# A change to a kernel

A Trainium2 kernel in Tile. Each change is traced through the code before it is run; then its result is given, and at the end why.

## The inputs

From the reference program:

~~~python
D_MODEL = 1024
BATCH = 1
SEQ = 256
DEPTH = 1
GRID_W = 64
CTX_LEN = 256
HEAD_DIM = 64
EPS = 1e-6
A_WIDTH = D_MODEL // 4
A_HEADS = A_WIDTH // HEAD_DIM
A_CHUNK = 128
B_WIDTH = D_MODEL // 2
B_HEADS = B_WIDTH // HEAD_DIM
B_KV_HEADS = 2
B_GROUP = B_HEADS // B_KV_HEADS
B_KV_WIDTH = B_KV_HEADS * HEAD_DIM
Q_BLOCK = 128
ROPE_AXIS_DIM = HEAD_DIM // 2
ROPE_BASE = 10000.0
C_WIDTH = D_MODEL // 4
C_HEADS = C_WIDTH // HEAD_DIM
C_CHUNK = 64
MIX_WIDTH = A_WIDTH + B_WIDTH + C_WIDTH
OFF_B = 2 * A_WIDTH
OFF_KV = OFF_B + B_WIDTH
OFF_C = OFF_KV + 2 * B_KV_WIDTH
OFF_G = OFF_C + 4 * C_WIDTH
IN_WIDTH = OFF_G + C_WIDTH
N_GROUPS = 4
EXPERTS_PER_GROUP = 8
N_EXPERTS = N_GROUPS * EXPERTS_PER_GROUP
TOP_K = 2
D_FF_EXPERT = D_MODEL // 2
MOE_BLOCK = 128
DEPTH_2 = 2
N_MIXERS = 2
N_MLA_LAYERS = (DEPTH_2 + N_MIXERS - 1) // N_MIXERS
N_HYENA_LAYERS = DEPTH_2 // N_MIXERS
MLA_HEADS = 8
Q_LORA = 256
KV_LORA = 128
QK_NOPE = 128
QK_ROPE = 64
QK_HEAD = QK_NOPE + QK_ROPE
def setup_inputs(seed=0):
    out = dict(first_inputs(seed))
    for name, value in second_inputs(seed + 1).items():
        if name != "x":
            out[name + "_2"] = value
    return out
def setup_inputs(seed=0):
    import zlib
    import numpy as np
    out = dict(_drawn_inputs(seed))
    spreads = {}
    factors = {'ctx': 2.843,
     'norm1_w': 5.013,
     'b_s': 6.331,
     'q_norm_w': 8.0,
     'k_norm_w': 8.0,
     'hgrn_norm_w': 8.0,
     'norm2_w': 3.578,
     'b_grp': 8.0,
     'b_exp': 7.807,
     'norm_mix_g_2': 3.288,
     'norm_ffn_g_2': 3.407,
     'mla_q_a_g_2': 8.0,
     'mla_kv_a_g_2': 8.0,
     'mla_q_norm_g_2': 8.0,
     'mla_k_norm_g_2': 8.0,
     'hy_b_in_2': 4.047,
     'hy_conv_b_2': 3.316,
     'hy_f_freq1_2': 8.0,
     'hy_f_freq2_2': 8.0,
     'hy_f_freq3_2': 7.081,
     'moe_bg_2': 8.0,
     'moe_be_2': 8.0}
    for name, (base, spread) in spreads.items():
        noise = np.random.default_rng([zlib.crc32(name.encode()), seed]).standard_normal(out[name].shape)
        drawn = base * np.exp(spread * noise) if base else spread * noise
        out[name] = __import__('jax').numpy.asarray(drawn.astype(out[name].dtype))
    for name, factor in factors.items():
        out[name] = (out[name] * factor).astype(out[name].dtype)
    return out
~~~

## The kernel

This version passes the check below. Parts that the changes do not touch are left out, as marked.

~~~python
from contextlib import ExitStack
import math
import numpy as np
import concourse.bass as bass
from concourse import mybir
from concourse.bass import ds
F32 = mybir.dt.float32
# ... lines 8 to 13 stand in the diff
PSUM = bass.MemoryType.PSUM
ENG = mybir.EngineType
D = 1024
# ... lines 17 to 23 stand in the diff
    def __init__(self, tc, es):
        self.tc, self.nc = tc, tc.nc
        self.n = 0
        self.last = [None] * 3
        self.const = es.enter_context(self.pool("const"))
        self.ps = {}
    def t(self, pool, shape, dt=F32, tag=None, **kw):
        self.n += 1
        tag = tag or f"t{self.n}"
        return pool.tile(shape, dt, tag=tag, name=f"{tag}_{self.n}", **kw)
    def pool(self, name, bufs=1, **kw):
        return self.tc.tile_pool(name=name, bufs=bufs, reuse_waits="tile", **kw)
    def later(self):
        es = ExitStack()
        for i in self.last:
            es.enter_context(self.tc.issue_after(i.ins))
# ... lines 40 to 44 left out
    def held(self):
        self.ahead -= 1
        return self.tc.issue_after(self.newt.ins) if self.newt and self.ahead < 0 else ExitStack()
# ... lines 48 to 50 left out
    def bank(self, name="bank"):
        return self.t(self.ps[name], [P, 512], F32, tag=name)
# ... lines 53 to 56 left out
def make_consts(k):
    nc, c = k.nc, k.const
    jp = k.t(c, [P, P], I32, "jp")
    nc.gpsimd.iota(jp, pattern=[[1, P]], base=0, channel_multiplier=-1)
    k.ident = k.t(c, [P, P], F32, "ident")
    nc.vector.tensor_scalar(k.ident, jp, 0.0, None, op0=ALU.is_equal)
    k.before = k.t(c, [P, P], BF16, "before")
    nc.vector.tensor_scalar(k.before, jp, 0.0, None, op0=ALU.is_gt)
    k.ones_bf = k.t(c, [P, P], BF16, "ones_bf")
    nc.vector.memset(k.ones_bf, 1.0)
    k.io64 = k.t(c, [P, CAP], F32, "io64")
# ... lines 68 to 73 stand in the diff
    (eng_copy or k.nc.scalar.copy)(h, src)
    k.nc.vector.tensor_tensor(l, src, h.bitcast(F32), op=ALU.subtract)
def first_max(k, pool, x, w, down, name):
    nc = k.nc
    n = x.shape[1]
    t = lambda w, tag: k.t(pool, [P, n, w], F32, name + tag)
    m, e, f = t(1, "m"), t(w, "e"), t(1, "f")
    nc.vector.tensor_reduce(m[:, :, 0], x, axis=AX.X, op=ALU.max)
    nc.vector.tensor_tensor(e, x, m.to_broadcast([P, n, w]), op=ALU.is_equal)
    nc.vector.tensor_tensor(e, e, down[:, None, :].to_broadcast([P, n, w]), op=ALU.mult)
    nc.vector.tensor_reduce(f[:, :, 0], e, axis=AX.X, op=ALU.max)
    nc.vector.tensor_tensor(e, e, f.to_broadcast([P, n, w]), op=ALU.is_equal)
    return m, e
class Route:
    def __init__(self, k, pool, NE, EPG, name):
        self.k, self.nc, self.pool, self.NE, self.EPG, self.name = k, k.nc, pool, NE, EPG, name
    def t(self, shape, tag, dt=F32):
        return self.k.t(self.pool, [P] + shape, dt, self.name + tag)
    def choose(self, pl, r, crow):
        k, nc, NE, EPG = self.k, self.nc, self.NE, self.EPG
        NL = NE + EPG
# ... lines 95 to 98 left out
        rows = lg.rearrange("p t g e -> p (t g) e")
        down = k.down[:, 8 - EPG:]
        split = lambda a: a.rearrange("p (t g) e -> p t g e", t=2)
        m1, oh1 = first_max(k, self.pool, rows, EPG, down, self.name + "a")
        l2 = self.t([10, EPG], "l2")
        nc.vector.scalar_tensor_tensor(l2, oh1, -3.0e38, rows, op0=ALU.mult, op1=ALU.add)
# ... lines 105 to 107 left out
        self.v, self.ohs = [m[:, :, 1:, 0] for m in (m1, m2)], [o[:, :, 1:] for o in (oh1, oh2)]
        self.gb = self.goh[:, :, :, None].to_broadcast([P, 2, 4, EPG])
        A, Ab = self.t([2, 4, EPG], "A"), self.t([2, NE], "Ab", BF16)
        nc.vector.tensor_tensor(A, self.ohs[0], self.ohs[1], op=ALU.add)
        nc.vector.tensor_tensor(Ab.rearrange("p t (g e) -> p t g e", g=4), A, self.gb, op=ALU.mult)
        pp = k.bank()
        pos = self.pos = pp[:, :3 * NE].rearrange("p (a e) -> p a e", a=3)
# ... lines 115 to 119 left out
        self.posm = self.t([2, NE], "posm")
        self.done = nc.vector.scalar_tensor_tensor(self.posm, pos[:, :2], 1.0, Ab, op0=ALU.add, op1=ALU.mult)
    def gates(self):
        k, nc, NE, EPG = self.k, self.nc, self.NE, self.EPG
        gx, gs = self.t([2, 4], "gx"), self.t([2, 1], "gs")
        nc.vector.tensor_tensor(gx, self.gl, self.gm.to_broadcast([P, 2, 4]), op=ALU.subtract)
        nc.scalar.activation(gx, gx, AF.Exp)
        nc.vector.tensor_reduce(gs[:, :, 0], gx, axis=AX.X, op=ALU.add)
        d8, d2 = self.t([2, 4], "d8"), self.t([2, 1], "d2")
        nc.vector.tensor_tensor(d8, self.v[1], self.v[0], op=ALU.subtract)
        nc.vector.tensor_tensor(d8, d8, self.goh, op=ALU.mult)
        nc.vector.tensor_reduce(d2[:, :, 0], d8, axis=AX.X, op=ALU.add)
        nc.scalar.activation(d2, d2, AF.Exp)
        den, g1, g2 = self.t([2, 1], "den"), self.t([2, 1], "g1"), self.t([2, 1], "g2")
        nc.vector.scalar_tensor_tensor(den, d2, 1.0, gs, op0=ALU.add, op1=ALU.mult)
# ... lines 135 to 149 stand in the diff
            nc.vector.tensor_scalar(self.flags[:, j], self.pos[:, 2], float(CAP * (j + 1)), None, op0=ALU.is_gt)
        nf = self.t([1], "nf")
        nc.vector.tensor_reduce(nf, self.flags, axis=AX.XY, op=ALU.add)
        self.ni = self.t([1], "ni", I32)
        nc.vector.tensor_copy(self.ni, nf)
    def count(self):
        k, nc, NE = self.k, self.nc, self.NE
        self.key = self.t([3 * NE], "key")
        nc.vector.tensor_scalar(self.key, k.io96[:, :3 * NE], -1.0, float(3 * NE), op0=ALU.mult, op1=ALU.add)
        self.nblk = nc.values_load(self.ni[0:1, 0:1], min_val=0, max_val=7)
def onehot(k, pool, r, g, tag):
    oh = k.t(pool, [P, 2, GE, CAP], F32R, tag)
    for t in range(2):
        k.chosen = k.nc.vector.tensor_tensor(
            oh[:, t], r.posm[:, t, g * GE:(g + 1) * GE, None].to_broadcast([P, GE, CAP]),
# ... lines 165 to 172 stand in the diff
        self.sb = es.enter_context(k.pool(name + "sb", 2))
        self.acc = [[k.acc() for h in range(2)] for t in range(2)]
        self.first = True
        self.xg, self.oh, self.st = {}, {}, {}
    def onehot(self, g, oh=None):
        self.oh[g] = oh or onehot(self.k, self.sb, self.r, g, "oh")
        self.xg[g] = {}
    def gather(self, g, c, oh=None, n=None):
# ... lines 181 to 204 stand in the diff
        g, i = divmod(e, GE)
        return self.xg[g][c][:, i * CAP:(i + 1) * CAP]
    def up_unit(self, e, u, w, x_of=None):
        s = self.state(e)
        if u == 0:
            s["p"] = self.k.bank()
        for j in range(2):
            c = 2 * u + j
            x = x_of(c) if x_of else self.x_of(e, c)
            for a in range(2):
                self.nc.tensor.matmul(s["p"][a * CAP:(a + 1) * CAP, :self.FF], x, w(a, c), start=(c == 0), stop=(c == 7))
    def evac(self, e):
        s = self.state(e)
        s["s"] = self.k.t(self.sb, [P, self.FF], F32, "s")
        self.nc.scalar.activation(s["s"], s["p"][:, :self.FF], AF.Copy)
    def turn(self, e):
        s, k = self.state(e), self.k
        pm = k.bank()
        for c in range(self.FF // P):
            self.nc.tensor.transpose(pm[:, c * P:(c + 1) * P], s["s"][:, c * P:(c + 1) * P], k.ident)
        s["t"] = pm[:, :self.FF].rearrange("p (c a s) -> p c a s", a=2, s=CAP)
    def silu(self, e):
        s = self.state(e)
        s["sg"] = self.k.t(self.sb, [P, self.FF // P, CAP], F32, "sg")
        self.nc.scalar.activation(s["sg"], s["t"][:, :, 0], AF.Silu)
# ... lines 230 to 241 stand in the diff
            nc.tensor.matmul(pm[:, t * W:(t + 1) * W], self.oh[g][:, t, i:i + 2].rearrange("p e s -> p (e s)"),
                             self.r.idg[:, t, :], start=True, stop=True)
        s["slots"] = pm
# ... lines 245 to 259 stand in the diff
            q["d", h] = self.k.bank()
        for i in range(2):
            self.nc.tensor.matmul(q["d", h][i * CAP:(i + 1) * CAP], self.state(2 * p + i)["av"][:, c], w[:, i],
                                  start=(c == 0), stop=(c == nk - 1))
# ... lines 264 to 276 stand in the diff
        s = self.pair(p)
        r = s["rows"]
        for t in range(2):
            for a in range(2):
                self.nc.tensor.matmul(self.acc[t][h], s["sc"][r, t], s["o", h][a][r],
                                      start=(a == 0 and self.first_of[h]), stop=(a == 1), skip_group_check=True)
        self.first_of[h] = False
    first_of = None
    def overflow(self, add):
        k, nc, r, NE = self.k, self.nc, self.r, self.NE
        wide, nck = self.FF == 512, self.FF // P
        r.count()
        with k.tc.If(r.nblk > 0):
            with k.tc.For_i(0, r.nblk, 1):
                T1 = lambda shape, tag, dt=F32: k.t(self.sb, shape, dt, "v" + tag, bufs=1)
                fl = r.flags.rearrange("p j e -> p (j e)")
                key, m = T1([P, 3 * NE], "key"), T1([P, 1], "m")
                nc.vector.tensor_tensor(key, fl, r.key, op=ALU.mult)
                nc.vector.tensor_reduce(m, key, axis=AX.X, op=ALU.max)
                sel = T1([P, 3, NE], "sel")
                nc.vector.tensor_scalar(sel.rearrange("p j e -> p (j e)"), key, m, None, op0=ALU.is_equal)
                nc.vector.tensor_tensor(fl, fl, sel.rearrange("p j e -> p (j e)"), op=ALU.subtract)
                ohe, sj, base = T1([P, NE], "ohe"), T1([P, 3], "sj"), T1([P, 1], "base")
                nc.vector.tensor_reduce(ohe, sel.rearrange("p j e -> p e j"), axis=AX.X, op=ALU.add)
                nc.vector.tensor_reduce(sj, sel, axis=AX.X, op=ALU.add)
                sj2, sj3 = T1([P, 3], "sj2"), T1([P, NE], "sj3")
                nc.vector.tensor_scalar(sj2, k.io96[:, 1:4], float(CAP), None, op0=ALU.mult)
                nc.vector.tensor_tensor(sj2, sj2, sj, op=ALU.mult)
                nc.vector.tensor_reduce(base, sj2, axis=AX.X, op=ALU.add)
                ef, ei = T1([P, 1], "ef"), T1([P, 1], "ei", I32)
                nc.vector.tensor_tensor(sj3, ohe, k.io96[:, :NE], op=ALU.mult)
                nc.vector.tensor_reduce(ef, sj3, axis=AX.X, op=ALU.add)
                nc.vector.tensor_copy(ei, ef)
                ereg = nc.values_load(ei[0:1, 0:1], engines=[ENG.SP], min_val=0, max_val=NE - 1)
                pe, p1 = T1([P, 2, NE], "pe"), T1([P, 2], "p1")
                nc.vector.tensor_tensor(pe, r.posm, ohe[:, None, :].to_broadcast([P, 2, NE]), op=ALU.mult)
                nc.vector.tensor_reduce(p1, pe, axis=AX.X, op=ALU.add)
                nc.vector.tensor_scalar(p1, p1, base, None, op0=ALU.subtract)
                oh = k.t(self.sb, [P, 2, 1, CAP], F32R, "oh")
                for t in range(2):
                    nc.vector.tensor_scalar(oh[:, t, 0], k.io64, p1[:, t:t + 1], None, op0=ALU.is_equal)
                e, g = "v", "v"
                self.xg[g] = {}
                self.st.pop(e, None)
                s = self.state(e)
                for c in range(8):
                    self.gather(g, c, oh, 1)
                    self.gathered(g, c, 1)
                x_of = lambda c: self.xg[g][c]
                def units(kind, u):
                    w = k.t(self.vpool, [P, 2, 512], F32, "vw", bufs=2)
# ... lines 328 to 332 left out
                        w = lambda a, c: w2[a][:, c % 2]
                    else:
                        w1 = units("g", u)
                        w = lambda a, c: w1[:, c % 2, a * 256:(a + 1) * 256]
                    self.up_unit(e, u, w, x_of)
                self.evac(e)
# ... lines 339 to 356 stand in the diff
                    out = q["d", h] = k.bank()
                    for u in range(nck // 2):
                        w = units("d", 2 * h + u if wide else h)
                        for i in range(2):
                            nc.tensor.matmul(out[r64], s["av"][:, 2 * u + i], w[:, i], start=(u == i == 0),
                                             stop=(2 * u + 2 == nck and i == 1))
# ... lines 363 to 367 left out
    def start(self, oh):
        self.onehot(0, oh)
# ... lines 370 to 372 left out
    def run(self):
        k, NE = self.k, self.NE
        self.first_of = [True, True]
        wide = self.FF == 512
        nck = self.FF // P
        seq = []
        for i in range(NE + 2):
            if i < NE:
                seq += [("g", i, u) for u in range(4)]
            for h in ([i % 2] if wide else [0, 1][:2 - i % 2 * 2]) if i >= 2 else []:
                seq += [("d", (i - 2) // 2, h * nck + u) for u in range(nck)]
        at = {}
        where = {x: n for n, x in enumerate(seq)}
        def add(n, f, *a):
            at.setdefault(n, []).append((f, a))
        for e in range(NE):
            n = where["g", e, 3]
            last = e == NE - 1
            add(n, self.evac, e)
            m = n + (0 if last else 2)
# ... lines 393 to 399 stand in the diff
                    d = where["d", e // 2, h * nck + nck - 1]
# ... lines 401 to 410 stand in the diff
            if kind == "d":
                self.down_unit(e, *divmod(u, nck), nck, self.load(kind, e, u))
            else:
                self.up_unit(e, u, self.load(kind, e, u))
            for f, a in at.pop(n, []):
# ... lines 416 to 423 left out
def offsets(spec):
    at, o = 0, {}
    for n, w in spec:
        o[n] = slice(at, at + w)
# ... lines 428 to 431 left out
def packed(g, invf):
# ... lines 433 to 444 left out
    rows = [g["q_norm_w"], g["k_norm_w"], g["hgrn_norm_w"], g["mla_q_norm_g_2"][:, P:], g["mla_k_norm_g_2"][:, P:],
            g["b_grp"], np.full((1, 4), -3.0e38, f32), g["b_exp"]]
    for l in range(2):
        rows += [g["moe_bg_2"][l:l + 1], g["moe_be_2"][l:l + 1]]
    r["v_rows"] = np.concatenate(rows + [invf], 1)
    routers = np.concatenate([g["w_grp"][0], np.zeros((D, 4), f32), g["w_exp"][0]] + [g[n][l] for l in range(2) for n in ("moe_wg_2", "moe_we_2")], 1)
# ... lines 451 to 476 left out
def host_consts():
# ... lines 478 to 482 left out
    ang = np.stack([row[:, None] * inv, col[:, None] * inv], axis=1).astype(f32)
# ... lines 484 to 491 left out
        same = (u // m) == (s // m)
# ... lines 493 to 502 left out
class Stream:
    def __init__(self, k, es, name, slots, size=2048, side="right", homes=None, once=()):
        self.k, self.name, self.size = k, name, size
        self.dma = k.nc.sync.dma_start
        self.homes = homes or [es.enter_context(k.pool(name, slots, side=side))]
        self.once, self.depth = list(once), slots
        self.items, self.idx, self.views = [], {}, {}
        self.next = 0
# ... lines 511 to 516 left out
    def add(self, key, fn):
        self.idx[key] = len(self.items)
        self.items.append((key, fn))
# ... lines 520 to 524 left out
    def get(self, key):
        self.upto(self.idx[key] + self.depth)
# ... lines 527 to 537 left out
    def pairs(self, *key):
        got, m = {}, self.size // 1024
        def pair(u):
            h, i = divmod(u, m)
            if h not in got:
                got[h] = self.get(key + (h,))
            return got[h][:, 2 * i:2 * i + 2]
        return pair
# ... lines 546 to 553 left out
def newton(k, pool, ssq, n, w, name):
# ... lines 555 to 561 left out
        at = 0
# ... lines 563 to 570 left out
    if w == 2:
# ... lines 572 to 576 left out
        for n, f in enumerate((1.0, 1.0, last)):
# ... lines 578 to 587 left out
def rms_rows(k, pool, x, name):
# ... lines 589 to 593 left out
    return newton(k, pool, (ssq[:, 0], ssq[:, 1]), D, 2, name)
def turned(k, pool, x, scale, shift, name, n=8, bank="bank"):
    hT = [k.t(pool, [P, n, T], F32R, name + a) for a in "hl"]
    for c in range(n):
        turn(k, pool, hT, x, c, None if scale is None else scale[:, c:c + 1], None if shift is None else shift[:, c:c + 1], bank)
    return hT
def turn(k, pool, hT, x, c, scale=None, shift=None, bank="bank"):
# ... lines 601 to 605 left out
    if shift is not None:
        v = k.t(pool, [P, T], F32, "hTv", bufs=2)
        nc.scalar.activation(v, pt[:, :T], AF.Identity, scale=scale, bias=shift)
        nc.vector.tensor_copy(h, v)
        k.turned = nc.vector.tensor_tensor(l, v, h.bitcast(F32), op=ALU.subtract)
    elif scale is not None:
        nc.scalar.activation(h, pt[:, :T], AF.Copy, scale=scale)
        k.turned = nc.vector.scalar_tensor_tensor(l, pt[:, :T], scale, h.bitcast(F32), op0=ALU.mult, op1=ALU.subtract)
    else:
        nc.scalar.activation(h, pt[:, :T], AF.Copy)
        k.turned = nc.vector.tensor_tensor(l, pt[:, :T], h.bitcast(F32), op=ALU.subtract)
def parts_of(k, pool, w):
# ... lines 618 to 620 left out
    k.last[0] = k.nc.scalar.activation(wh[:, :, :n], w, AF.Copy)
    with k.held():
        k.last[1] = k.nc.vector.tensor_tensor(wl[:, :, :n], w, wh[:, :, :n].bitcast(F32), op=ALU.subtract)
    return wh, wl
def dense(k, pool, jobs, w, KT=8, units=None):
    for u in range(KT // 2) if units is None else units:
        wh, wl = parts_of(k, pool, w(u))
        for out, xT, t, c0, n in jobs:
            for j in range(2):
                kt = 2 * u + j
                xh, xl = xT[0][:, kt, t * P:(t + 1) * P], xT[1][:, kt, t * P:(t + 1) * P]
                for a, (x, y) in enumerate(((xh, wh), (xl, wh), (xh, wl))):
# ... lines 633 to 641 left out
def rows_out(k, pool, cols, name):
    nc, n = k.nc, cols.shape[1]
    d = k.tc.dram_tile([n, P], F32, name=name)
# ... lines 645 to 650 left out
def row_in(k, pool, d, i, name):
    o = k.t(pool, [P, D], F32, name)
    k.nc.gpsimd.dma_start(o, d[i:i + 1].broadcast_to([P, D]))
    return o
def moe_prep(k, pool, l, g, ada, wr, br):
# ... lines 656 to 660 left out
    for c in range(8):
        nc.tensor.matmul(pt[:, :NL], ada[:, 24 + c:25 + c].to_broadcast([P, P]), wr[:, c], start=(c == 0), stop=(c == 7))
    crow = k.t(k.const, [P, NL], F32, f"crow{l}")
    nc.vector.tensor_tensor(crow, pt[:, :NL], br, op=ALU.add)
    return dict(s=cols[:, 8:16], crow=crow, rows=rows_out(k, pool, cols, f"mrows{l}"), wr=wr)
def cond_pads(k, cs):
# ... lines 667 to 672 left out
    nc.vector.tensor_reduce(k.pick, k.ident.rearrange("p (j a) -> p a j", a=32)[:, 0:2], axis=AX.X, op=ALU.add)
# ... lines 674 to 705 left out
class Block1:
    def __init__(self, k, I, xres):
        self.k, self.nc, self.I, self.x = k, k.nc, I, xres
        self.out = {}
    def first_loads(self, S):
        nc, I = self.nc, self.I
# ... lines 712 to 718 left out
        k, nc, I = self.k, self.nc, self.I
# ... lines 720 to 742 left out
    def hidden(self):
        k, nc = self.k, self.nc
        n1 = k.col("norm1_w")
        s1, sc = k.t(self.pa, [P, 8], F32, "s1"), k.t(self.pa, [P, 8], F32, "sc")
# ... lines 747 to 772 left out
    def mlp(self, z):
# ... lines 774 to 782 left out
        nc.vector.tensor_reduce(ss.rearrange("p (t h) -> p t h", t=2), sq.rearrange("p t (h d) -> p t h d", h=4),
                                axis=AX.X, op=ALU.add)
# ... lines 785 to 788 left out
        pm = k.bank()
# ... lines 790 to 852 left out
    def attn_head(self, t, h):
        k, nc = self.k, self.nc
        b, kv = 64 * (h % 2), h // 4
        sc = k.bank("sc")
        nc.tensor.matmul(sc, self.qT[b:b + 64, h // 2, t * P:(t + 1) * P], self.kT[b:b + 64, kv], start=True, stop=True)
        m = k.t(self.pm, [P, 1], F32, "am", bufs=3)
        nc.vector.tensor_reduce(m, sc, axis=AX.X, op=ALU.max, negate=True)
        nc.vector.tensor_scalar(m, m, 0.125, None, op0=ALU.mult)
        e, s = k.t(self.pm, [P, 512], F32, "ae", bufs=3), k.t(self.pm, [P, 1], F32, "as", bufs=3)
        nc.scalar.activation(e, sc, AF.Exp, bias=m, scale=0.125, accum_out=s)
# ... lines 863 to 940 left out
        for X, off in ((XS, 0), (XT, 896)):
# ... lines 942 to 977 left out
    def rec_scores(self, c, v):
# ... lines 979 to 983 left out
        for t in range(2):
            st = k.t(self.pm, [P, 2, P], F32, f"st{t}", bufs=1)
            for levels in ((0, 1, 2, 3), (4, 5, 6, 8)):
# ... lines 987 to 992 left out
                for i, l in enumerate(levels):
                    for h in range(2):
                        pv = pgs[h][:, i * P:(i + 1) * P]
# ... lines 996 to 1027 left out
        nc.vector.tensor_reduce(ss, sq, axis=AX.X, op=ALU.add)
# ... lines 1029 to 1038 left out
        nc.gpsimd.iota(a, pattern=[[1, P]], base=0, channel_multiplier=0)
        nc.gpsimd.iota(b, pattern=[[0, P]], base=0, channel_multiplier=1)
# ... lines 1041 to 1058 left out
def host_consts2():
# ... lines 1060 to 1063 left out
    sg = (-1.0) ** f
# ... lines 1065 to 1084 left out
class Block2:
    def __init__(self, k, I, x):
        self.k, self.nc, self.I, self.x = k, k.nc, I, x
        self.out = [None, None]
    def loads(self, tmp):
        k, nc, I = self.k, self.nc, self.I
# ... lines 1091 to 1158 left out
    def rotate(self, pool, out, x, n, t, which):
        k, nc = self.k, self.nc
        xg = k.t(pool, [P, 8, 64], F32, "rg")[:, :n]
# ... lines 1162 to 1215 left out
    def mla_keys(self, pool, pw, pq, w):
# ... lines 1217 to 1219 left out
        for u in range(2):
            wh, wl = parts_of(k, pw, w[:, 2 * u:2 * u + 2])
            for j in range(2):
                for t in range(2):
# ... lines 1224 to 1227 left out
                    av = acc.rearrange("p (h a d) -> p h a d", h=2, a=2)
# ... lines 1229 to 1241 left out
    def mla_attend(self, pool, i):
        k, nc = self.k, self.nc
        scale = 192.0 ** -0.5
# ... lines 1245 to 1247 left out
        for t in range(2):
            sc = k.bank("sc")
# ... lines 1250 to 1273 left out
        oh, ol = (a[:, 2 * i:2 * i + 2].rearrange("p h t -> p (h t)") for a in self.oT)
        nc.scalar.activation(oh, acc, AF.Copy)
        nc.vector.tensor_tensor(ol, acc, oh.bitcast(F32), op=ALU.subtract)
# ... lines 1277 to 1282 left out
    def project_out(self, pool):
        for h in range(2):
            residual(self.k, pool, self.x, self.out[h], self.g1, h)
    def filter_first(self, pool):
        k, nc, I = self.k, self.nc, self.I
# ... lines 1288 to 1298 left out
        for l in range(3):
# ... lines 1300 to 1302 left out
            nc.scalar.activation(a, pt[:64, :T], AF.Identity, scale=fv[:, 2 * l + 1:2 * l + 2], bias=fb[:, l:l + 1])
# ... lines 1304 to 1306 left out
    def filter_spectrum(self, pool, o, c, scratch):
# ... lines 1308 to 1316 left out
        nc.vector.tensor_tensor(hd, pt.rearrange("p (d t) -> p d t", d=2), dec[:, None, :].to_broadcast([P, 2, T]), op=ALU.mult)
        s, d = (k.t(pool, [P, T], F32, "f" + n) for n in "sd")
        ss, r = (k.t(pool, [P, 2], F32, "f" + n) for n in ("ss", "rr"))
        for i, junk in enumerate((s, d)):
# ... lines 1321 to 1327 left out
        nc.vector.scalar_tensor_tensor(d, hd[:, 0], r[:, 0:1], hd[:, 1], op0=ALU.mult, op1=ALU.subtract)
        yield
        pt = k.fbank()
        for n, src in enumerate((s, d)):
# ... lines 1332 to 1352 left out
    def hyena_proj(self, pool, pw, w, j, out):
        k, nc = self.k, self.nc
        acc = [k.acc() for _ in range(4)]
        for u in range(4):
            wh, wl = parts_of(k, pw, w(u))
            for i in range(4):
                for jj in range(2):
                    kt = 2 * u + jj
                    for a, (x, y) in enumerate(((0, wh), (1, wh), (0, wl))):
                        nc.tensor.matmul(acc[i][:, :T], y[:, jj, i * P:(i + 1) * P], self.hT[x][:, kt],
                                         start=(kt == 0 and a == 0), stop=(kt == 7 and a == 2))
        for i in range(4):
# ... lines 1365 to 1370 left out
            nc.scalar.activation(a, up[:, 1:T + 1], AF.Identity, scale=self.cw[:, 1, c:c + 1], bias=self.cb[:, c:c + 1])
# ... lines 1372 to 1374 left out
    def long_conv(self, pool, K, zT, gate, out):
        k, nc = self.k, self.nc
        z = k.t(pool, [P, 2, 512], F32, "z", bufs=1)
        for n, op in enumerate((ALU.add, ALU.subtract)):
# ... lines 1379 to 1384 left out
        Y = k.t(pool, [P, 2, 2, 512], F32, "Y", bufs=1)
        for f in range(2):
# ... lines 1387 to 1392 left out
            Yf = [Y[:, f, n].rearrange("p (c d) -> p c d", c=4) for n in range(2)]
# ... lines 1394 to 1398 left out
            nc.vector.tensor_tensor(Yf[1], Yf[1], b, op=ALU.subtract)
        for i in range(0, 4, 2):
            pt = k.bank()
            for ii in range(2):
                for n in range(2):
                    for f in range(2):
                        nc.tensor.matmul(pt[:, (2 * n + ii) * P:(2 * n + ii + 1) * P], Y[:, f, n, (i + ii) * P:(i + ii + 1) * P],
                                         self.unfold[:, f, n], start=(f == 0), stop=(f == 1))
            c = slice(i, i + 2)
# ... lines 1408 to 1412 left out
            nc.vector.tensor_tensor(y[:, :, P:][:, :, ::-1], e, o, op=ALU.subtract)
# ... lines 1414 to 1418 left out
def ffn_in(k, tmp, rp, x, M):
    nc = k.nc
    r = rms_rows(k, rp, x, "rx")
# ... lines 1422 to 1424 left out
    for c in range(8):
# ... lines 1426 to 1432 left out
        else:
            nc.scalar.activation(xT[:, c], pt, AF.Copy, scale=M["s"][:, c:c + 1])
# ... lines 1435 to 1438 left out
def ffn_rows(k, tmp, x, r, srow, shrow, h2h):
    nc = k.nc
    hs = []
    for t in range(2):
        h = k.t(tmp, [P, D], F32, "h2", bufs=2)
# ... lines 1444 to 1446 left out
        nc.scalar.activation(h2h[:, t], h, AF.Copy)
# ... lines 1448 to 1465 left out
class Phase:
    def __init__(self, k, es):
        self.k, self.es = k, es
    def __call__(self, name, bufs=1, es=None, side="left"):
        return (es or self.es).enter_context(self.k.pool(name, bufs, side=side))
# ... lines 1471 to 1511 left out
def moe_phase(k, I, x, l, M, after=None, store=None):
    nc, tc = k.nc, k.tc
    NE, FF = (32, 512) if l is None else (16, 256)
    pre = "m1" if l is None else f"n{l}"
    with ExitStack() as es:
        ph = Phase(k, es)
        k.psum(es, fill=1, acc=4, bank=3)
        hp = ph(pre + "h")
# ... lines 1520 to 1522 left out
        else:
            S = Stream(k, es, "ring", RINGS[pre], 4096)
# ... lines 1525 to 1527 left out
        def load(kind, e, u):
# ... lines 1529 to 1535 left out
        def fetch(w, kind, e, u):
# ... lines 1537 to 1539 left out
            elif l is None:
                src = I["w13"][ds(e, 1), u // 2][:, :, "gu".index(kind), u % 2 * 2:u % 2 * 2 + 2]
            elif kind == "d":
                src = I["moe_w_down_2"][l, ds(e, 1), u]
            else:
                src = I["moe_w_in"][l, ds(e, 1)][:, :, 2 * u:2 * u + 2]
            nc.sync.dma_start(w, src.rearrange("a p c f -> p (a c) f"))
        h2h, h2l = k.t(hp, [P, 2, D], F32R, "h2h"), k.t(hp, [P, 2, D], F32R, "h2l")
        with ExitStack() as e1:
            if l is None:
# ... lines 1550 to 1555 stand in the diff
            hs = ffn_rows(k, tmp, x, r, srow, shrow, h2h)
            R.choose(pl, r, M["crow"])
            oh = onehot(k, hp, R, 0, "oh0")
            with tc.issue_after(k.chosen.ins):
                last = k.rowed
                for t in range(2):
                    i = (nc.gpsimd if t in LOP else nc.vector).tensor_tensor(h2l[:, t], hs[t], h2h[:, t].bitcast(F32), op=ALU.subtract)
                    if t in LOP:
                        last = i
# ... lines 1565 to 1571 stand in the diff
            with tc.issue_after(m.gathers.ins):
                R.gates()
            with (tc.manual_schedule() if str(l) in MAN else ExitStack()):
                m.run()
            if after:
                with tc.issue_after(m.ready.ins), tc.issue_after(last.ins), ExitStack() as e2:
                    after(ph("pl", 2, es=e2))
# ... lines 1579 to 1584 stand in the diff
                    if store:
                        store(h)
            add()
            m.overflow(add)
            k.newt = None
def block1(k, I, x, b2, prep):
    b = Block1(k, I, x)
    nc = k.nc
    with ExitStack() as es:
        ph = Phase(k, es)
        ep = es.enter_context(ExitStack())
        k.psum(ep, bank=4, acc=4)
# ... lines 1597 to 1625 left out
        k.psum(ep, bank=3, acc=4, fill=1)
        fill = [(None, j) for j in range(4, 12)] + [(0, j) for j in range(NA0)]
        def filler(pe):
# ... lines 1629 to 1634 left out
            elif j >= 9:
# ... lines 1636 to 1647 left out
        b.pm = ph("pm", es=eg)
# ... lines 1649 to 1667 left out
        def p4():
            out, oc = wi(4)
            V["v"], V["vc"] = b.keep(out, "v", 0, 256, nc.scalar.copy), b.keep(oc, "vc", 0, 256, nc.scalar.copy)
            b.sg = b.keep(out, "sg", 256, 256, act(AF.Silu))
        def p1():
            b.attn_q(b.pm, wi(1)[0])
# ... lines 1674 to 1681 left out
        steps = {"r": lambda: rec.pop(0)(), "0": p0, "1": p1, "2": p2, "3": p3, "4": p4, "h": hw,
                 "c": lambda: b.ctx_state(V["clf"], V["ckk"], V["vc"]), "k": lambda: b.attn_keys(b.pm, *V["kv"]),
# ... lines 1684 to 1689 left out
        k.psum(ep, bank=2, po=1, ao=1, sc=2, pt=1, fill=1)
        b.pm = ph("pa2")
# ... lines 1692 to 1696 left out
        def parts(n):
            if n == 0:
                b.yT = [k.t(b.phc, [P, 8, T], F32R, "hcT" + a) for a in "hl"]
                b.g1 = row_in(k, b.pm, b.g1d, 0, "g1row")
# ... lines 1701 to 1710 left out
        for n in PLAN:
            if n == "|":
                ep.close()
                k.psum(ep, pt=2, sc=2, out=2, ao=2)
# ... lines 1715 to 1720 left out
        for h in range(2):
            residual(k, b.pm, b.x, b.out[h], b.g1, h)
    k.last_fill = SB.last
    return b
def mla(k, I, x, b2, prep):
    nc, tc = k.nc, k.tc
    with ExitStack() as es:
        ph = Phase(k, es)
        ep = es.enter_context(ExitStack())
        k.psum(ep, bank=3, acc=4, fill=1)
# ... lines 1731 to 1752 left out
        def filler(pe):
# ... lines 1754 to 1757 left out
            elif l == 0 and j >= 9:
# ... lines 1759 to 1767 left out
        with ExitStack() as e2:
            pm, pw = ph("pm", es=e2), ph("pw", 2, es=e2)
            b2.mla_latent(pm, pm, pw, SA.pairs("wd", 0))
# ... lines 1771 to 1773 left out
        with ExitStack() as e2:
            pm, pw = ph("pm", es=e2), ph("pw", 2, es=e2)
            b2.mla_queries(pm, pw, pq, [lambda j=j: SA.get(("uq", j)) for j in range(3)])
            assert fillers() == "k"
            b2.mla_keys(pm, pw, pq, SA.get("ukv"))
# ... lines 1779 to 1783 left out
        k.psum(ep, bank=2, sc=2, pv=1, out=2, fill=1)
# ... lines 1785 to 1790 left out
        b2.project(pw, wo[1], b2.oT, 1, range(4), "sc")
        b2.g1 = row_in(k, pp, b2.g1d, 0, "g1row")
# ... lines 1793 to 1795 left out
def hyena(k, I, x, b2, prep):
    nc = k.nc
    with ExitStack() as es:
# ... lines 1799 to 1813 left out
        def filler(pe):
            j = fill.pop(0)
            b2.ada(1, j, pf, SB, pe)
            if j == 5:
                b2.g1 = row_in(k, pg, rows_out(k, pf, k.ada[1][:, 16:24], "g1b"), 0, "g1row")
            elif j >= 9:
# ... lines 1820 to 1834 left out
        X = {}
        def proj(j):
            o, h = divmod(j, 2)
            X[o, h] = k.t(px, [P, 4, T], F32, f"x{o}", bufs=2)
            b2.hyena_proj(pi, pw, SA.pairs("hi", j), j, X[o, h])
        def conv(o, h):
            z, gate = (X[2, h], X[0, h]) if o == 0 else (X[0, h], X[1, h])
            b2.long_conv(pz, K[o, h], z, gate, gate)
            spectra(4)
        def out(u):
            if u == 0:
                b2.out = [[k.acc() for _ in range(2)] for _ in range(2)]
            y = [k.t(pz, [P, 4, T], F32R, "z"), k.t(pz, [P, 4, T], F32R, "Y")]
            hilo(k, y[0], y[1], X[1, u], lambda o, i: nc.scalar.activation(o, i, AF.Copy))
            for h in range(2):
                w = SA.get(("ho", h, u))
                for c in range(0, 4, 2):
                    wp = parts_of(k, pw, w[:, c:c + 2])
                    for t in range(2):
                        for i in range(2):
                            for a, (x, v) in enumerate(((0, 0), (1, 0), (0, 1))):
# ... lines 1856 to 1887 left out
def body(tc, I, out):
    nc = tc.nc
    with ExitStack() as es:
# ... lines 1891 to 1899 left out
        def rows(m, name, pool, ada, j, *args):
# ... lines 1901 to 1922 left out
        moe_phase(k, I, x, 1, M[1], store=store)
# ... lines 1924 to 1928 left out
    arrays, I = {}, {}
# ... lines 1930 to 1932 left out
        I[name] = nc.dram_tensor(f"in_{name}_dram", a.shape, mybir.dt.from_np(a.dtype), kind="ExternalInput").ap()
# ... lines 1934 to 1938 left out
~~~

## The check

Each version is built for the chip and then run in the instruction-level simulator with its race detector on. The run must end, and the outputs must be finite and agree with the reference within bounds. A version can fail by a data race, a semaphore race, a deadlock, NaN or inf, wrong values, a read of memory that it has not written, or a refusal by the build. The simulator fills memory that was never written with NaN and refuses most reads of bytes that still belong to an earlier tile. Tile gives a tile its slot at its first write; tiles of one tag take their slots in the order in which the code first writes them, while other ready work may be reordered; a deadlock over slots is found when the kernel is built.

## Change 1, to the kernel above

~~~diff
--- before.py
+++ after.py
@@ -8,6 +8,7 @@
 F32R = mybir.dt.float32r
 BF16 = mybir.dt.bfloat16
 I32 = mybir.dt.int32
+U32 = mybir.dt.uint32
 AF = mybir.ActivationFunctionType
 ALU = mybir.AluOpType
 AX = mybir.AxisListType
@@ -17,7 +18,7 @@
 T = 256
 P = 128
 CAP = 64
-GE = 4
+GE = 8
 BIG = 1.0e30
 XG = 8
 class Ctx:
@@ -68,6 +69,8 @@
     nc.gpsimd.iota(k.io64, pattern=[[1, CAP]], base=1, channel_multiplier=0, allow_small_or_imprecise_dtypes=True)
     k.io96 = k.t(c, [P, 96], F32, "io96")
     nc.gpsimd.iota(k.io96, pattern=[[1, 96]], base=0, channel_multiplier=0, allow_small_or_imprecise_dtypes=True)
+    k.place = k.t(c, [P, 2, 2], F32, "place")
+    nc.gpsimd.iota(k.place, pattern=[[T, 2], [P, 2]], base=1, channel_multiplier=1, allow_small_or_imprecise_dtypes=True)
     k.down = k.t(c, [P, 8], F32, "down")
     nc.vector.tensor_scalar(k.down, k.io96[:, :8], -1.0, 8.0, op0=ALU.mult, op1=ALU.add)
 def hilo(k, h, l, src, eng_copy=None):
@@ -135,15 +138,19 @@
         nc.vector.reciprocal(g1, den)
         nc.vector.tensor_tensor(g2, g1, d2, op=ALU.mult)
         G, G2 = self.t([2, NE], "G"), self.t([2, NE], "G2")
-        for o, oh, g in ((G, self.ohs[0], g1), (G2, self.ohs[1], g2)):
+        H, H2 = self.t([2, NE], "H"), self.t([2, NE], "H2")
+        for n, (o, q, oh, g) in enumerate(((G, H, self.ohs[0], g1), (G2, H2, self.ohs[1], g2))):
             nc.vector.tensor_tensor(o.rearrange("p t (g e) -> p t g e", e=EPG), oh, self.gb, op=ALU.mult)
+            nc.vector.tensor_tensor(q, o, k.place[:, n, :, None].to_broadcast([P, 2, NE]), op=ALU.mult)
             nc.vector.tensor_tensor(o, o, g.to_broadcast([P, 2, NE]), op=ALU.mult)
         nc.vector.tensor_tensor(G, G, G2, op=ALU.add)
-        idg = self.t([2, P + 2 * NE], "idg", F32R)
+        idg = self.t([2, P + 4 * NE], "idg", F32R)
         nc.vector.tensor_copy(idg[:, :, :P], k.ident[:, None, :].to_broadcast([P, 2, P]))
-        gv = idg[:, :, P:].rearrange("p t (e a) -> p t e a", a=2)
-        nc.vector.tensor_copy(gv[:, :, :, 0], G)
-        nc.vector.tensor_tensor(gv[:, :, :, 1], G, gv[:, :, :, 0].bitcast(F32), op=ALU.subtract)
+        self.info = gv = idg[:, :, P:].rearrange("p t (e a) -> p t e a", a=4)
+        nc.vector.tensor_tensor(gv[:, :, :, 0], H, H2, op=ALU.add)
+        nc.vector.tensor_copy(gv[:, :, :, 1], G)
+        nc.vector.tensor_tensor(gv[:, :, :, 2], G, gv[:, :, :, 1].bitcast(F32), op=ALU.subtract)
+        nc.vector.tensor_tensor(gv[:, :, :, 3], H, H, op=ALU.subtract)
         self.idg = idg
         self.flags = self.t([3, NE], "flags")
         for j in range(3):
@@ -165,8 +172,9 @@
             k.io64[:, None, :].to_broadcast([P, GE, CAP]), op=ALU.is_equal)
     return oh
 class Moe:
-    def __init__(self, k, es, name, r, h2h, h2l, load, NE, FF):
+    def __init__(self, k, es, name, r, h2h, h2l, load, NE, FF, Y):
         self.k, self.nc, self.r = k, k.nc, r
+        self.Y, self.ND = Y, NE // 2 - (1 if FF == 512 else 2)
         self.h2h, self.h2l = h2h, h2l
         self.load = load
         self.NE, self.FF, self.name = NE, FF, name
@@ -181,24 +189,17 @@
         k, nc = self.k, self.nc
         n = n or GE
         oh = self.oh[g] if oh is None else oh
-        N = n * CAP
-        o = c % 2 * 256
-        if o == 0:
-            self.gp = k.bank()
+        self.gp = k.bank()[:, :n * CAP]
         for a, h in enumerate((self.h2h, self.h2l)):
             for t in range(2):
-                i = nc.tensor.matmul(self.gp[:, o:o + N], h[:, t, c * P:(c + 1) * P],
+                i = nc.tensor.matmul(self.gp, h[:, t, c * P:(c + 1) * P],
                                      oh[:, t], start=(a == t == 0), stop=(a == t == 1))
         return i
     def gathered(self, g, c, n=None):
         k, nc = self.k, self.nc
         n = n or GE
-        if c % 2 == 0:
-            return
-        xg = k.t(self.sb, [P, 2, n * CAP], F32, "xg", bufs=XG)
-        self.gathers = nc.scalar.activation(xg, self.gp.rearrange("p (a s) -> p a s", a=2)[:, :, :n * CAP], AF.Copy)
-        for j in range(2):
-            self.xg[g][c - 1 + j] = xg[:, j]
+        xg = self.xg[g][c] = k.t(self.sb, [P, n * CAP], F32, "xg", bufs=XG)
+        self.gathers = nc.scalar.activation(xg, self.gp, AF.Copy)
     def state(self, e):
         return self.st.setdefault(e, {})
     def x_of(self, e, c):
@@ -230,12 +231,12 @@
     def act(self, e):
         s = self.state(e)
         s["av"] = self.k.t(self.sb, [P, self.FF // P, CAP], F32, "a", bufs=3)
-        self.nc.vector.tensor_tensor(s["av"], s["t"][:, :, 1], s["sg"], op=ALU.mult)
+        self.acted = self.nc.vector.tensor_tensor(s["av"], s["t"][:, :, 1], s["sg"], op=ALU.mult)
     def pair(self, p):
         return self.st.setdefault(("pair", p), {})
     def slots(self, p):
         k, nc, s = self.k, self.nc, self.pair(p)
-        W = P + 2 * self.NE
+        W = P + 4 * self.NE
         pm = k.bank()
         g, i = divmod(2 * p, GE)
         for t in range(2):
@@ -245,15 +246,40 @@
     def slots_out(self, p):
         k, nc, s = self.k, self.nc, self.pair(p)
         pm = s["slots"]
-        W = P + 2 * self.NE
-        sc = k.t(self.sb, [P, 2, P], F32R, "sc")
+        W = P + 4 * self.NE
+        sc = k.t(self.sb, [P, 2, P], F32R, "sc", bufs=1)
         pv = pm[:, :2 * W].rearrange("p (t w) -> p t w", t=2)
         nc.scalar.activation(sc, pv[:, :, :P], AF.Copy)
         gt = k.t(self.sb, [P, 1], F32, "gt")
         for i in range(2):
-            rows, c = slice(i * CAP, (i + 1) * CAP), P + 4 * p + 2 * i
+            rows, c = slice(i * CAP, (i + 1) * CAP), P + 4 * (2 * p + i) + 1
             nc.vector.tensor_reduce(gt[rows], pv[rows, :, c:c + 2], axis=AX.XY, op=ALU.add)
         s["sc"], s["gt"], s["rows"] = sc, gt, slice(0, P)
+    def places(self, g):
+        k, nc = self.k, self.nc
+        n = GE // 2
+        pm = k.bank()
+        for j in range(n):
+            for i in range(2):
+                for t in range(2):
+                    nc.tensor.matmul(pm[i * CAP:(i + 1) * CAP, 4 * j:4 * j + 4], self.oh[g][:, t, 2 * j + i],
+                                     self.r.info[:, t, g * GE + 2 * j + i], start=(t == 0), stop=(t == 1))
+        pv = pm[:, :4 * n].rearrange("p (j a) -> p j a", a=4)
+        gt, idx, z = k.t(self.sb, [P, n], F32, "gts"), k.t(self.sb, [P, n], U32, "idx"), k.t(self.sb, [P, n], F32, "free", bufs=1)
+        nc.vector.tensor_reduce(gt, pv[:, :, 1:3], axis=AX.X, op=ALU.add)
+        nc.vector.tensor_scalar(z, pv[:, :, 0], 0.0, 4096.0, op0=ALU.is_equal, op1=ALU.mult)
+        nc.vector.scalar_tensor_tensor(idx, pv[:, :, 0], -1.0, z, op0=ALU.add, op1=ALU.add)
+        for j in range(n):
+            s = self.pair(g * n + j)
+            s["gt"], s["idx"] = gt[:, j:j + 1], idx[:, j:j + 1]
+    def out_rows(self, p, h):
+        k, nc, s = self.k, self.nc, self.pair(p)
+        if h == 0:
+            s["y"] = k.t(self.sb, [P, D], F32, "y")
+        nc.scalar.activation(s["y"][:, h * 512:(h + 1) * 512], s["d", h], AF.Copy, scale=s["gt"])
+        if h:
+            self.sent = nc.gpsimd.indirect_dma_start(self.Y, bass.IndirectOffsetOnAxis(ap=s["idx"], axis=0), s["y"], None,
+                                                     bounds_check=2 * T - 1, oob_is_err=False)
     def down_unit(self, p, h, c, nk, w):
         q = self.pair(p)
         if c == 0:
@@ -264,13 +290,14 @@
     def out_hi(self, p, h):
         s, k, nc = self.pair(p), self.k, self.nc
         r = s["rows"]
-        oh = k.t(self.sb, [P, 512], F32R, "o_h")
+        s["ot"] = k.t(self.sb, [P, D], F32R, "y")
+        oh = s["ot"][:, :512]
         nc.scalar.activation(oh[r], s["d", h][r], AF.Copy, scale=s["gt"][r])
         s["oh", h] = oh
     def out_lo(self, p, h):
         s, k, nc = self.pair(p), self.k, self.nc
         oh, r = s["oh", h], s["rows"]
-        ol = k.t(self.sb, [P, 512], F32R, "o_l")
+        ol = s["ot"][:, 512:]
         nc.vector.scalar_tensor_tensor(ol[r], s["d", h][r], s["gt"][r], oh[r].bitcast(F32), op0=ALU.mult, op1=ALU.subtract)
         s["o", h] = (oh, ol)
     def scatter(self, p, h):
@@ -339,18 +366,18 @@
                 self.turn(e)
                 self.silu(e)
                 self.act(e)
-                W = P + 2 * NE
+                W = P + 4 * NE
                 q = self.pair(e)
                 r64 = q["rows"] = slice(0, CAP)
                 pm = k.bank()
                 for t in range(2):
                     nc.tensor.matmul(pm[r64, t * W:(t + 1) * W], oh[:, t, 0], r.idg[:, t, :], start=True, stop=True)
                 pv = pm[r64, :2 * W].rearrange("p (t w) -> p t w", t=2)
-                q["sc"] = k.t(self.sb, [P, 2, P], F32R, "sc")
+                q["sc"] = k.t(self.sb, [P, 2, P], F32R, "sc", bufs=1)
                 nc.scalar.activation(q["sc"][r64], pv[:, :, :P], AF.Copy)
                 gx, q["gt"] = T1([CAP, 2, NE, 2], "gx"), k.t(self.sb, [P, 1], F32, "gt")
                 for t in range(2):
-                    nc.vector.tensor_tensor(gx[:, t], pv[:, t, P:].rearrange("p (e a) -> p e a", a=2),
+                    nc.vector.tensor_tensor(gx[:, t], pv[:, t, P:].rearrange("p (e a) -> p e a", a=4)[:, :, 1:3],
                                             ohe[r64, :, None].to_broadcast([CAP, NE, 2]), op=ALU.mult)
                 nc.vector.tensor_reduce(q["gt"][r64], gx.rearrange("p t e a -> p (t e a)"), axis=AX.X, op=ALU.add)
                 for h in range(2):
@@ -393,7 +420,10 @@
             add(m, self.turn, e)
             add(m, self.silu, e)
             add(m, self.act, e)
-            if e % 2 == 0:
+            if e % 2 == 0 and e // 2 < self.ND:
+                for h in range(2):
+                    add(where["d", e // 2, h * nck + nck - 1], self.out_rows, e // 2, h)
+            elif e % 2 == 0:
                 add(n - 1, self.slots, e // 2)
                 add(n, self.slots_out, e // 2)
                 for h in range(2):
@@ -401,10 +431,12 @@
                     add(d, self.out_hi, e // 2, h)
                     add(d, self.out_lo, e // 2, h)
                     add(d + 2, self.scatter, e // 2, h)
+        for g in range(NE // GE):
+            add(where["g", g * GE + 1, 1], self.places, g)
         for g in range(1, NE // GE):
             add(where["g", g * GE - 3, 0], self.onehot, g)
-            for c in range(8):
-                n = where["g", g * GE - 2 + c // 4, c % 4]
+            for c, u in enumerate((1, 1, 2, 2, 3, 4, 4, 5)):
+                n = where["g", g * GE - 1, 0] + u
                 add(n, self.gather, g, c)
                 add(n, self.gathered, g, c)
         for n, (kind, e, u) in enumerate(seq):
@@ -1550,6 +1582,11 @@
                 k.t(ph("pad", es=e1), [P, PAD * 256], F32, "pad")
             rp = ph(pre + "r", es=e1, side="left" if l is None else "right")
             tmp = ph(pre + "t", es=e1)
+            Y = tc.dram_tile([2 * T, D], F32, name=pre + "Y")
+            zero = k.t(rp, [P, D], F32, "zero")
+            nc.gpsimd.memset(zero, 0.0)
+            for c in range(2 * T // P):
+                nc.gpsimd.dma_start(Y[c * P:(c + 1) * P], zero)
             shrow, srow = (row_in(k, rp, M["rows"], i, n) for i, n in enumerate(("shrow", "srow")))
             pl, r = ffn_in(k, tmp, rp if l is None else tmp, x, M)
             R = Route(k, hp, NE, NE // 4, pre)
@@ -1565,7 +1602,7 @@
                     else:
                         low = i
         with ExitStack() as e1:
-            m = Moe(k, e1, pre, R, h2h, h2l, load, NE, FF)
+            m = Moe(k, e1, pre, R, h2h, h2l, load, NE, FF, Y)
             m.fetch = fetch
             m.low = low
             m.start(oh)
@@ -1579,6 +1616,14 @@
             op = m.vpool = ph(pre + "o", es=e1)
             with tc.issue_after(last.ins):
                 g2 = row_in(k, op, M["g2"], 0, "g2row")
+            for h, t in ((0, 0), (0, 1), (1, 0), (1, 1)):
+                y, c = k.t(op, [P, 2, 512], F32, "vw", bufs=2), slice(h * 512, (h + 1) * 512)
+                with tc.issue_after(m.sent.ins):
+                    nc.gpsimd.dma_start(y, Y.rearrange("(c t p) d -> t p c d", c=2, p=P)[t][:, :, c])
+                with tc.issue_after(m.acted.ins):
+                    nc.vector.tensor_tensor(y[:, 0], y[:, 0], y[:, 1], op=ALU.add)
+                    nc.vector.tensor_tensor(y[:, 0], y[:, 0], g2[:, c], op=ALU.mult)
+                    nc.vector.tensor_tensor(x[:, t, c], x[:, t, c], y[:, 0], op=ALU.add)
             def add():
                 for h in range(2):
                     residual(k, op, x, [m.acc[t][h] for t in range(2)], g2, h)
~~~

### Trace

1. The hunks in order.
- U32 added; `GE` 4→8. One-hots become [P,2,8,64]: 4 KiB each.
- `k.place` [P,2,2] by iota.
- `gates`: tiles `H`, `H2`; `idg` has 4 columns per expert.
- `Moe` takes `Y` and sets `ND`: 15 of 16 pairs when wide, 6 of 8 when narrow.
- `gather`/`gathered`: one full bank and one `xg` tile per chunk.
- `act` records `acted`.
- `slots_out`: new gate columns; `sc` goes from 2 slots to `bufs=1`.
- `places` and `out_rows`: row numbers, then a scatter DMA to `Y`.
- `out_hi`/`out_lo`: both halves in one tile of tag `y`.
- `overflow`: new widths and gate columns.
- `run`: new placement of the callbacks.
- `moe_phase`: DRAM tile `Y` is zeroed and later read back into `x`.

2. Is the row number right? `pattern=[[T, 2], [P, 2]], base=1, channel_multiplier=1` gives place[p,n,t] = 1 + 256n + 128t + p, that is 1..512. `q` is formed from `o` before `o` is multiplied by the gate, so H holds onehot × place. A token's two choices are different experts, so `H + H2` never adds two places in one cell. Column 3 is `H - H`, a written zero. The names H, H2, G and the `info` view are all written before the first read. Values to 512 are small integers; the Trainium skill does not say how float32r rounds, but the one-hot products carry only these short mantissas. The placement closes.

3. Do `places` rows match? For j, i, t the output is `pm[i * CAP:(i + 1) * CAP, 4 * j:4 * j + 4]`, with the t=0 matmul starting and t=1 stopping. The PSUM page says a first matmul clears the written-bits of the whole bank × quadrants; could the j=1 start damage j=0? By then the j=0 group is complete, and only bits are cleared, not data. Partitions 0–63 and 64–127 are different quadrants. All values read are written. An empty slot has place 0, so z = 4096 and idx = 4095, above `bounds_check=2 * T - 1` = 511. Filled slots give 0..511. Each vector instruction takes at most one PSUM tensor input. Closed.

4. Scatter duplicates: the DMA page warns that repeated destination rows in one scatter lose data. Each (token, choice) occupies one slot of one expert, and empty slots are out of bounds, so in-bounds indices are unique. `s["y"]` is written in both halves over 128 partitions before the DMA at h=1.

5. Are all bytes of `Y` written before the read-back? Four DMAs `Y[c * P:(c + 1) * P]`, c=0..3, cover 512 rows. The scatters and the reads use the same DRAM tile, so Tile's access tracking orders zero → scatter → read. `issue_after(m.sent.ins)` by itself is only an issue order, and issue order on a DMA queue is not completion; the data dependency supplies the wait. The view `"(c t p) d -> t p c d"` reads row 256c + 128t + p, matching step 2. Dropped or undirected rows stay zero; pairs 15 (wide) or 6, 7 (narrow) go through `acc`, overflow tokens likewise. Nothing is counted twice.

6. `xg`: 8 slots, now 8 tiles per group, so group g+1 reuses chunk c's slot while expert 8g+7 still runs. Offsets are 1,1,2,2,3,4,4,5. After unit 1, chunks 0–3 are consumed, and gathers 0,1 reuse slots 0,1. After unit 2: 2,3. After unit 3: 4. Wide: +4 and +5 are d units. Narrow, expert 7 (odd, no d units): +4 is ("g",8,0) and +5 is ("g",8,1). Unit (8,0) needs 0,1; (8,1) needs 2,3; (8,2) needs 4,5, with 5 made after (8,0); (8,3) needs 6,7, with 7 made after (8,1). Every producer precedes its reader.

7. Banks: 3 slots. `gather` uses 8·64·4 = 2 KiB, exactly one bank, and is evacuated by the next callback. Wide at d1: the d bank, the turn bank until `act`, then one gather bank: 3 at most. `places` at ("g",8g+1,1) stands beside `p`: 2, and for g=0 the turn bank until `act` as well: 3. `slots` spans 2·(128+128) = 512 columns when wide, 2·192 = 384 when narrow. Fits.

8. `places` for g is at expert 8g+1; the first `out_rows` of pair 4g is at i = 8g+2. The gate and index exist in time. `gts` and `idx` have two slots: group g is last used at i = 8g+9, and the third tile comes at expert 8g+17. Fine. For pairs past `ND`, `slots_out` replaces `gt` later.

9. `sc` with `bufs=1`: does the write of the next pair come before the last read of the previous one? Wide: only pair 15, no conflict. Narrow: pairs 6 and 7. `slots_out(7)` sits at ("g",14,3). Pair 6's d units come at i=14, after those g units, and its scatters at ("d",6,1)+2 and ("d",6,3)+2. So sc7's write stands in code before sc6's readers, and scatter(6) needs `out_hi(6)`, an ACT instruction later in code than sc7's.

10. Does that close a cycle? If Tile may reorder, sc7 is merely unready; `out_hi(6)`, `out_lo(6)` and scatter(6) need nothing from sc7. Banks meanwhile: slots7 held, `p`14 freed by `evac`, leaving two for d6 h0, turn 14 and d6 h1 in turn. `gt` has two slots: gt6 and gt7. `y` has two: ot6 h0, ot6 h1. So scatter(6) finishes and sc7 proceeds. If the code order were binding on ACT, it would deadlock: `with (tc.manual_schedule() if str(l) in MAN else ExitStack())` decides, and the value of `MAN` is left out. The danger is real for l = 0 or 1 in `MAN` only.

11. `y` tag: wide, y13, y14, ot15 h0, ot15 h1. Each waits for an earlier send or an earlier scatter; no inversion. Narrow: ot7 h0 needs ot6 h0, whose scatter is at the end of pair 6, before pair 7's d units. `first_of` is True until pair 15 or 6, so `acc` starts there on all four banks.

12. Overflow: `gp` is 64 columns, `gx` takes columns 1:3 of 4, and `self.xg[g][c]` is a [P,64] tile. `ohe` broadcast shapes match.

13. Read-back: `y` [P,2,512] is tag `vw`, two slots, four tiles in turn, each freed by its last vector add. `x` is updated before `residual`.

14. Space: +4 KiB in `sb` for `oh`, +2 KiB for `oh0`, `idg` +0.5 KiB, `H`/`H2` +0.5 KiB, `zero` +4 KiB in a temporary pool; `sc` −1 KiB; `y` equals the old `o_h` plus `o_l`. The ring sizes are left out, so no total can be formed.

15. Weighing: indices, gates, `Y` coverage, `xg` reuse and banks all close. The riskiest new access is sc7 on one slot; it closes by reordering of ready work, and turns into a build-time deadlock only under an unseen manual schedule for the narrow layers. The forecast is a pass, with deadlock the next likeliest.

Verdict before the run: it passes the check (chance of passing: 62 in 100).

### Result

The version deadlocked.

~~~text
DeadlockException: Deadlock detected!
Tile vw_1819_7962 (needed by I-7963, InstDMACopy from kernel.py::1622) is waiting for a slot of tag 'vw' of pool 'n0o' (bufs=2); all of that tag's slots are held by vw_1817_7952, vw_1818_7957.
Tile sc_1798_7860 (needed by I-7861, InstActivation from kernel.py::252) is waiting for a slot of tag 'sc' of pool 'n0sb' (bufs=1); all of that tag's slots are held by sc_1781_7781.
Tile bank_1805_7880 (needed by I-7881, InstMatmult from kernel.py::288) is waiting for a slot of tag 'bank' of pool 'psbank' (bufs=3); all of that tag's slots are held by bank_1796_7851, bank_1800_7865, bank_1802_7873.
If the tiles on a line above must be live at the same time, raise bufs= for their tag or give some of them another tag.
  line 1980, in kernel: with _tile.TileContext(nc) as tc:
~~~

## Trying a fix

Step 9 found the order and step 10 named the deadlock: `sc_1798` is pair 7's tile, written by `slots_out`, and `sc_1781` is pair 6's, still owed its scatters. The banks 1796, 1800 and 1802 are slots 7, d6 h0 and turn 14; 1805 is d6 h1. Scalar work evidently stays in code order. The change's `bufs=1` set it off; pair 7's slots must follow pair 6's scatters.

~~~diff
--- before.py
+++ after.py
@@ -425,6 +425,6 @@
                     add(where["d", e // 2, h * nck + nck - 1], self.out_rows, e // 2, h)
             elif e % 2 == 0:
-                add(n - 1, self.slots, e // 2)
-                add(n, self.slots_out, e // 2)
+                add(where["g", e + 1, 2], self.slots, e // 2)
+                add(where["g", e + 1, 3], self.slots_out, e // 2)
                 for h in range(2):
                     d = where["d", e // 2, h * nck + nck - 1]
~~~

Pair 6's last scatter stands at ("g",15,1); slots 7 now comes at ("g",15,2) and its copy at ("g",15,3), before pair 7's first d unit. One `sc` slot then serves in code order, with no added space. At that point slots 7 stands beside p15, whose bank `evac` frees before turn 15 takes one, so the three banks suffice, and d7 h0 follows the evacuation. The `vw` wait should vanish with the rest. A second fault hidden behind the deadlock, or a left-out callback tied to the old position, is the remaining risk. Chance of passing: 77 in 100.

The patched version was refused by the build.

~~~text
DOES NOT COMPILE: (Matmult: I-3003)Source Kernel "kernel:"File "kernel.py",line 265 [INTERNAL_ERROR] [NCC_IXCG864] ISA check failed
 6# 0x000055843365959B in bin/walrus_driver
[cut]
~~~

### A second try, on top of the first

The deadlock is gone: this version reached code generation, so the first cause held, and a fault that it hid now shows. The trace after NCC_IXCG864 is cut and names no rule, but line 265 is the matmul of `places`. Both its operands are F32R, and for i=1 its 64 outputs start at partition 64. The Trainium skill's PSUM page says that float32r matmuls force col_grp=0xf, all four column groups; 64 outputs that start in the third likely break the check. The other printed F32R matmuls start at partition 0: `slots` fills 128 rows, `overflow` uses `r64`. `up_unit` writes the upper half too, but with F32 `xg` tiles. Reading both operands as F32 gives a matmul that may start at 64 and keeps the layout of `idx` and `gts`.

~~~diff
--- before.py
+++ after.py
@@ -263,6 +263,6 @@
             for i in range(2):
                 for t in range(2):
-                    nc.tensor.matmul(pm[i * CAP:(i + 1) * CAP, 4 * j:4 * j + 4], self.oh[g][:, t, 2 * j + i],
-                                     self.r.info[:, t, g * GE + 2 * j + i], start=(t == 0), stop=(t == 1))
+                    nc.tensor.matmul(pm[i * CAP:(i + 1) * CAP, 4 * j:4 * j + 4], self.oh[g][:, t, 2 * j + i].bitcast(F32),
+                                     self.r.info[:, t, g * GE + 2 * j + i].bitcast(F32), start=(t == 0), stop=(t == 1))
         pv = pm[:, :4 * n].rearrange("p (j a) -> p j a", a=4)
         gt, idx, z = k.t(self.sb, [P, n], F32, "gts"), k.t(self.sb, [P, n], U32, "idx"), k.t(self.sb, [P, n], F32, "free", bufs=1)
~~~

Both operands become F32, the form that `up_unit` already uses at partition 64, and the same words are read: one-hots, places to 512 and the two gate parts. Shapes, banks and order stay. The risk is that the refusal concerned another field, such as the four-column moving operand, or that a fault in the scatter DMA or its offsets appears once the matmul builds. The match with the forced column groups makes a pass likelier than not. Chance of passing: 80 in 100.

The patched version passed the check.

The run confirms that both refusals are gone; the patched version was not run on a chip. The pair of patches cures the faults. It gives up `slots(7)` ahead of pair 6's down units and F32R in `places`; wide pair 15 is moved too. "pair 7's slots must follow pair 6's scatters" is too strong: a second `sc` slot would also supply what is needed.

## Why change 1 failed

Two tiles of one tag that are live at once need two slots when the engine that fills the later one keeps code order, since the readers of the earlier one wait on work queued behind that fill. The starting kernel took the pool's 2 slots for `sc`, which covered pairs 6 and 7. The value of `MAN` is left out, so it is inferred from the deadlock report that layer `n0` keeps code order.

The second fault is the form of the matmul in `places`. By the Trainium skill's PSUM page a float32r matmul takes all four column groups, so one that writes 64 outputs from partition 64 is likely what the build refused. The starting kernel wrote its printed float32r outputs from partition 0.

On a chip. The build stops while the instructions are being ordered, so no program exists and nothing reaches a chip.

The trace in hindsight. Step 9 found the inversion and step 10 named the cycle and the narrow layer, then dismissed it: "If Tile may reorder, sc7 is merely unready". The printed `with (tc.manual_schedule() if str(l) in MAN else ExitStack())` already showed that some layers may not reorder, as the step itself admits.

Step 7 did not count the narrow layer's banks at ("d",6,1), where all three are taken. Step 10's "leaving two for d6 h0, turn 14 and d6 h1 in turn" needs the blocked activations to run first.

Step 3 ended with "Closed" after the written-bits, the quadrants and the values. It did not ask whether an F32R matmul may put 64 outputs at partition 64, and that was the second fault, hidden until the deadlock was gone.

The sums in step 14 recount correctly for the wide layer. In a narrow layer `idg` grows by only 0.25 KiB, and `H` and `H2` together take only 0.25 KiB. The patched version passed with the rest of the change as the trace read it.

To carry over. When a change lowers `bufs` for a tag, list in code order each tile's first write and the last read of the tile whose slot it must take. If the write comes first, do not rely on reordering to save it unless the code shows that the work may be reordered, and count the banks held meanwhile. For a new matmul, check the dtype of its operands together with the partition at which its output starts.
